# A change to a kernel

A Trainium2 kernel in raw Bass. Each change is traced through the code before it is run; then its result is given, and at the end why.

## The inputs

From the reference program:

~~~python
D_MODEL = 1024
BATCH = 1
SEQ = 1024
DEPTH = 1
DEC_BATCH = 8
DEC_SEQ = 1
PAST_LEN = 1024
PAGE_SIZE = 128
HEAD_DIM = 64
H_A = 8
KV_A = 2
G_A = H_A // KV_A
H_B = 8
WINDOW_A = 128
DILATIONS = ((128, 1), (512, 4), (2048, 16))
WINDOW_B = 2048
BLOCK = 128
BAND = 128
ROT_DIM = HEAD_DIM // 4
ROPE_THETA = 500000.0
Q_A = H_A * HEAD_DIM
K_A = KV_A * HEAD_DIM
Q_B = H_B * HEAD_DIM
D_MIX = Q_A + Q_B
D_IN = Q_A + 2 * K_A + 3 * Q_B
SPLITS = (Q_A, Q_A + K_A, Q_A + 2 * K_A, Q_A + 2 * K_A + Q_B, Q_A + 2 * K_A + 2 * Q_B)
PEER_HEADS = 8
PEER_QDIM = 256
N_KEYS = 128
N_EXPERTS = N_KEYS * N_KEYS
PEER_TOPK = 16
PEER_CHUNK = 128
EPS = 1e-6
kernel_name = 'hymba_swa_sink_dilated_peer_step'
_drawn_inputs = setup_inputs
def setup_inputs(seed: int = 0) -> dict:
    key = jax.random.key(seed)
    ks = jax.random.split(key, 17)
    nrm = lambda k, shape, scale: scale * jax.random.normal(k, shape, jnp.float32)
    w_a_buf = min(WINDOW_A, PAST_LEN)
    w_b_buf = min(WINDOW_B, PAST_LEN)
    return {
        'x_prompt': nrm(ks[0], (BATCH, SEQ, D_MODEL), 1.0),
        'x_sample': nrm(ks[1], (DEC_BATCH, DEC_SEQ, D_MODEL), 1.0),
        'cache_swa_kv': nrm(ks[2], (DEPTH, DEC_BATCH, w_a_buf, 2, KV_A, HEAD_DIM), 1.0),
        'cache_dil_kv': nrm(ks[3], (DEPTH, DEC_BATCH, w_b_buf, 2, H_B, HEAD_DIM), 1.0),
        'attn_norm': 1.0 + nrm(ks[4], (DEPTH, D_MODEL), 0.02),
        'w_in': nrm(ks[5], (DEPTH, D_MODEL, D_IN), D_MODEL ** -0.5),
        'sinks': nrm(ks[6], (DEPTH, H_A), 0.5),
        'out_norm_a': 1.0 + nrm(ks[7], (DEPTH, Q_A), 0.02),
        'out_norm_b': 1.0 + nrm(ks[8], (DEPTH, Q_B), 0.02),
        'w_out': nrm(ks[9], (DEPTH, D_MIX, D_MODEL), D_MIX ** -0.5),
        'ffn_norm': 1.0 + nrm(ks[10], (DEPTH, D_MODEL), 0.02),
        'peer_w_q': nrm(ks[11], (DEPTH, D_MODEL, PEER_HEADS * PEER_QDIM), D_MODEL ** -0.5),
        'peer_sub_keys': nrm(ks[12], (DEPTH, PEER_HEADS, 2, N_KEYS, PEER_QDIM // 2), (PEER_QDIM // 2) ** -0.5),
        'peer_u': nrm(ks[13], (DEPTH, N_EXPERTS, D_MODEL), D_MODEL ** -0.5),
        'peer_v': nrm(ks[14], (DEPTH, N_EXPERTS, D_MODEL), PEER_HEADS ** -0.5),
        'final_norm': 1.0 + nrm(ks[15], (D_MODEL,), 0.02),
    }
def setup_inputs(seed=0):
    import zlib
    import numpy as np
    out = dict(_drawn_inputs(seed))
    spreads = {}
    factors = {'sinks': 6.324,
     'out_norm_a': 10.429,
     'out_norm_b': 10.375,
     'ffn_norm': 10.481,
     'final_norm': 8.112}
    for name, (base, spread) in spreads.items():
        noise = np.random.default_rng([zlib.crc32(name.encode()), seed]).standard_normal(out[name].shape)
        drawn = base * np.exp(spread * noise) if base else spread * noise
        out[name] = jnp.asarray(drawn.astype(out[name].dtype))
    for name, factor in factors.items():
        out[name] = (out[name] * factor).astype(out[name].dtype)
    return out
~~~

## The kernel

This version passes the check below. Parts that the changes do not touch are left out, as marked.

~~~python
from contextlib import ExitStack
import concourse.bass as bass
from concourse import mybir
F32 = mybir.dt.float32
U32 = mybir.dt.uint32
I32 = mybir.dt.int32
ALU = mybir.AluOpType
ACT = mybir.ActivationFunctionType
AX_X = mybir.AxisListType.X
P = 128
D = 1024
NT = 8
NS = 8
KD = D // P
# ... lines 15 to 27 left out
GROUPS = ((0,), (1, 2), (3, 4), (5, 6), (7, SAMPLE))
ORDER = tuple(t for g in GROUPS for t in g)
OI = {t: i for i, t in enumerate(ORDER)}
RU, RV = 6, 7
ROWS = 3
# ... lines 33 to 39 left out
GROUP_OF = {t: g for g, group in enumerate(GROUPS) for t in group}
PARTS = tuple((c, half) for c in CHUNKS for half in range(2))
EARLY = 1
HELD = [("kva", 0)] + [x for x in PARTS if x[0] not in ("kva", "kb")]
LAST = len(GROUPS) - 1
W_LOADS = [[("in", 0, ("kva", 1)), ("out", 0, (1, 0))], [("in", 0, ("kb", 0)), ("out", 0, (1, 1))],
# ... lines 46 to 72 left out
    for c, half in PARTS:
# ... lines 74 to 107 left out
def sample_stages():
# ... lines 109 to 111 left out
    out += [("ssc", 0, 0, 1, 1.5, 0.0), ("ssm", 0, 0, 1, 0.0, 2.5), ("sse", 0, 0, 1, 0.0, 0.0),
            ("ssd", 0, 0, 1, 0.0, 1.5), ("spr", 0, 0, 1, 1.5, 0.0), ("spe", 0, 0, 1, 0.0, 0.0)]
    out += [("spv", r, 0, 2, 2.2, 0.0) for r in range(NS)]
    out += [("sod", 0, 0, 1, 0.0, 2.0), ("sfo", 0, 0, 1, 1.8, 0.0), ("so", 0, 0, 1, 0.0, 1.2)]
# ... lines 116 to 127 stand in the diff
    keys = 0.4 * len(group)
    def scores(h):
        out = []
# ... lines 131 to 164 left out
def pick_u(p):
    if p < AHEAD:
        return ("f", p)
    if p < AHEAD + NS:
        return ("s", p - AHEAD)
    if p < NT * P + NS:
        return ("f", p - NS)
    return None
def pick_v(p):
    return pick_u(p - LAG) if p >= LAG else None
def section_of(p):
    last = pick_u(p - 1) if p else None
# ... lines 177 to 181 left out
def tile_of(pick):
    return SAMPLE if pick[0] == "s" else pick[1] // P
# ... lines 184 to 190 left out
def times_of(s):
    kind, a, b = s[:3]
    sample = SAMPLE in (a, b) if kind in ("ze", "z") else a == SAMPLE
    n = a + 1 if kind in ("s", "sm", "se", "p", "pe", "v") else 0
    first = n == 1
# ... lines 196 to 224 left out
def merged(queues):
    queues = [list(q) for q in queues]
    spread = (1.0, SPREAD)
# ... lines 228 to 235 left out
SPREAD = 1.8
SLACK = 2.0
HOP = 0.15
def filled(first, second):
    taken = second.index(("z", ("kb", 1), GROUPS[EARLY][-1])) + 1
    lines, known, out = (first, second), ({}, {}), []
    for line, inputs in zip(lines, known):
        at = places_in(line)
        inputs.update({n: inputs_of(n, line, at) for n in range(len(line))})
    ends, free, next_ = ({}, {}), {}, [0, 0]
# ... lines 246 to 259 left out
        for on, time in times_of(lines[i][n]):
            now = free[on] = max(now, free.get(on, 0.0)) + time
        ends[i][n] = now
# ... lines 263 to 267 left out
def inputs_of(n, stages, places):
    s = stages[n]
    kind, a, b = s[:3]
    def at(*key):
        return [places[key]] if key in places else []
    def last(*kinds):
        return [m for m in range(n) if stages[m][0] in kinds][-1:]
    def items(k, back):
        before = [m for m in range(n) if stages[m][0] == k]
        return before[-back:-back + 1] if back > 1 else before[-1:]
# ... lines 278 to 294 stand in the diff
        return at("sm", a, b)
    if kind == "p":
        return at("se", a, b) + items("pe", two) + (items("vo", 2) if a == 0 else []) + (last("zv") + last("hv") + last("ng") if b == 0 else [])
# ... lines 298 to 317 left out
    if kind == "gd":
        return at("ge", a, b)
    return {
        "xq": last("nt") + (last("v") if a % 2 else []), "xg": at("xq", a, 0),
# ... lines 322 to 329 stand in the diff
def weights_of(n):
    s = BASE[n]
    if s[0] == "z" and s[2] == GROUPS[GROUP_OF[s[2]]][0]:
        chunks = [("in", GROUP_OF[s[2]], s[1])]
# ... lines 334 to 346 left out
    kind, g, part = chunk
# ... lines 348 to 352 left out
BASE = [s for phase in PHASES for s in (filled(*phase) if phase[-1] == projection_stages(EARLY) else merged(phase))]
AT = places_in(BASE)
# ... lines 355 to 357 left out
class Planner:
# ... lines 359 to 368 left out
        self.part_end, self.begins = {}, {}
# ... lines 370 to 379 left out
        self.ends = {}
        self.landed, self.sent, self.dma, self.pool = {}, 0, 0.0, 0.0
# ... lines 382 to 430 left out
    def pick_line(self, e):
        out = []
        for p in range(PLACES):
            ended, before, final = section_of(p), section_of(p - 1) if p else None, final_at(p)
            if e == "DVE":
                out += [("dot", p, 1.34)] if pick_u(p) is not None else []
                out += [("arg", ended, 0.85)] if ended is not None else []
                out += [("gate", before, 0.3)] if before is not None else []
                out += [("weigh", p, 1.4)] if pick_v(p) is not None else []
                out += [("fsum", final, 1.4)] if final is not None else []
# ... lines 441 to 446 stand in the diff
            else:
                out += [("weigh", p, 1.85)] if pick_v(p) is not None else []
# ... lines 449 to 491 left out
        pick = pick_v(p)
        return ("s", 0) if pick[0] == "s" else ("f", pick[1] // TOPK)
# ... lines 494 to 501 stand in the diff
                    n = self.given[need[1]]
                    return self.part_end.get((n, 0))
                return 0.0
            if kind == "tanh":
# ... lines 506 to 508 left out
            if kind == "fsum":
                last = max((q for q in self.on_pe if self.on_pe[q] and OI[tile_of(pick_v(q))] <= OI[p]), default=None)
# ... lines 511 to 541 left out
        for kind, q, time in self.picks[e][self.pick[e]:self.pick[e] + 40]:
# ... lines 543 to 552 left out
    def send(self):
# ... lines 554 to 566 left out
        if older is None:
            last = AT["z", HELD[3 if k == "u" else -1], GROUPS[EARLY][-1]]
# ... lines 569 to 583 left out
        self.landed[g] = self.dma + 1.6
        self.sent += 1
        if k == "v":
            at = self.landed[g]
# ... lines 588 to 590 left out
    def plan(self):
        while True:
# ... lines 593 to 595 left out
            for e in ENGINES:
# ... lines 597 to 600 left out
                first = None
                if stage is not None:
                    n = self.parts[e][self.base[e]][0]
                    first = (max(now, stage), 0 if self.by[n] <= self.place() else 2, "stage")
                if pick is not None:
                    at = max(now, pick)
                    other = (at, 1, "pick")
                    first = other if first is None else min(first, other)
# ... lines 609 to 633 left out
        for kind, p, _ in self.picks["DVE"][self.pick["DVE"]:]:
# ... lines 635 to 639 left out
        for kind, x in self.order[e]:
# ... lines 641 to 646 left out
    def in_time(self):
        at = [(self.part_end[n, len(times_of(s)) - 1], 0, n, ("stage", s)) for n, s in enumerate(BASE)]
# ... lines 649 to 657 left out
Z_ITEMS = [(s[1][0], s[2]) for s in BASE if s[0] == "z" and s[1][1]]
# ... lines 659 to 682 left out
PE_ORD = {p: i for i, p in enumerate(PE_PLACES)}
# ... lines 684 to 692 left out
def build(nc, x_all, xT_all, cache_swa, cache_dil, w_in, sinks, w_out, w_q, keys, peer_u, peer_v, ident, gain_cols,
          ffn_gain, final_gain, rope_cs, mask_b, mask_a, mask_sb, mask_sa, iota16, eye8, eye_tok, head_mask, h_rows,
          y_p, y_s, swa_p, dil_p, swa_s, dil_s):
    with ExitStack() as ctx:
        def sb(name, shape, dt=F32):
            return ctx.enter_context(nc.sbuf_tensor(name, shape, dt))
        def pb(name, shape):
            return ctx.enter_context(nc.psum_tensor(name, shape, F32))
        def sem(name):
            return ctx.enter_context(nc.semaphore(name))
        def need(eng, s, n):
            if n > 0:
                eng.wait_ge(s, n)
        def scratch(name, shape):
            return nc.dram_tensor(name, shape, F32, kind="Internal").ap()
# ... lines 708 to 720 left out
        T = sb("T", [P, 2, KD * WIDE])
        qT = sb("qT", [P, 2, KD, P])
        S = sb("S", [P, D + 256])
        PT = sb("PT", [P, 10, P])
        o_all = sb("o_all", [P, D])
        accs = sb("accs", [P, ROWS, D])
        hb = sb("hb", [P, ROWS, D])
# ... lines 728 to 737 left out
        diag = sb("diag", [P, 4, P])
        idn = sb("idn", [P, P])
        gcol = sb("gcol", [P, 2, KD])
# ... lines 741 to 744 left out
        tok8 = sb("tok8", [64, 8])
# ... lines 746 to 799 left out
        hT = [T[:, g % 2, 0:KD * width_of(group)].rearrange("p (k n) -> p k n", k=KD)
# ... lines 801 to 810 left out
        def h_of(t):
            return S[0:NS, 0:D] if t == SAMPLE else hb[:, t % ROWS, :]
        def zbuf_of(c, t):
            return (early_zbuf if GROUP_OF[t] == EARLY else zbuf)[ZBUF[c, t] % 2]
        def sums_of(g, j):
# ... lines 816 to 825 stand in the diff
            i, w = HELD.index(part), COLS[part[0]][1]
            if i == 0:
                return vRf[:, 6144:6144 + 4 * w]
            return (uRf if i < 4 else vRf)[:, 2048 * ((i - 1) % 3):2048 * ((i - 1) % 3) + 4 * w]
        def columns(t):
            return slice(P * PLACE_IN_GROUP[t], P * PLACE_IN_GROUP[t] + rows_of(t))
# ... lines 832 to 846 left out
        s_pB, s_pA = PTf[:, 320:584], PTf[:, 584:720]
        s_own = PTf[0:8, 720:736].rearrange("p (s n) -> p s n", s=2)
        s_pTn = PTf[:, 736:864].rearrange("p (s n) -> p s n", s=2)
        s_o = o_all[0:8, :]
        VBf = VB[:, :, :].rearrange("p t n -> p (t n)")
        s_rows = VBf[0:NS, 0:2 * HEADS * KEYS]
        s_pairs = VBf[0:64, 2048:2048 + 2 * KEYS]
        s_max, s_nm = s_small[:, 0:2], s_small[:, 2:4]
# ... lines 855 to 861 stand in the diff
        c2_in = sem("c2_in")
        keys_in = sem("keys_in")
# ... lines 864 to 866 left out
        x_in = [sem(f"x_in{i}") for i in range(ROWS)]
# ... lines 868 to 871 left out
        y_out = [sem(f"y_out{i}") for i in range(ROWS)]
# ... lines 873 to 893 left out
        a_te = sem("a_te")
        a_pv = sem("a_pv")
        a_rd = sem("a_rd")
        a_o = sem("a_o")
# ... lines 898 to 900 left out
        n_t = sem("n_t")
        n_T = sem("n_T")
        o_mm = sem("o_mm")
        o_x2 = sem("o_x2")
        o_sq = sem("o_sq")
# ... lines 906 to 911 stand in the diff
        k_ev = sem("k_ev")
        r_top = sem("r_top")
# ... lines 914 to 923 left out
        u_used = sem("u_used")
# ... lines 925 to 940 left out
        s_bT = sem("s_bT")
        s_bTe = sem("s_bTe")
# ... lines 943 to 945 left out
        s_out = sem("s_out")
# ... lines 947 to 950 left out
        Z_UPTO = [sum(len(CHUNKS) * len(GROUPS[i]) for i in range(g + 1)) for g in range(len(GROUPS))]
# ... lines 952 to 958 left out
        def _(sp):
            def chunk_of(part):
                c, half = part
# ... lines 962 to 966 left out
            def load_weights(b, i):
                kind, g, part = W_LOADS[b][i]
                if i:
                    was, wg, wpart = W_LOADS[b][i - 1]
                    if was == "in":
                        sp.wait_ge(z_mm, Z_PARTS[wpart, GROUPS[max(wg, EARLY)][-1]])
                    elif was == "out":
                        sp.wait_ge(o_mm, 2 * OI[GROUPS[wg][-1]] + wpart[0] + 1)
# ... lines 975 to 987 left out
            for b in range(4):
                for i in range(len(W_LOADS[b]) - 1):
                    at = user_of(W_LOADS[b][i])
                    kind, g, part = W_LOADS[b][i + 1]
                    if kind == "out" and g == LAST and part[0] == 0:
                        at = ("sfo", 0, 0)
                    next_load.setdefault(at, []).append((b, i + 1))
            def load_xT(t):
                sp.dma_start(xT_flat[t], xT_all[:, D * t:D * t + KD * rows_of(t)]).then_inc(xT_in[t], 16)
            def load_x(t):
                need(sp, y_out[t % ROWS], 16 * (t // ROWS))
                if t == GROUPS[EARLY][-1]:
                    sp.wait_ge(x_mm, EARLY + 1)
                sp.dma_start(accs[:, t % ROWS, :], x_all[t * P:(t + 1) * P, :]).then_inc(x_in[t % ROWS], 16)
            def load_sample_x():
                sp.wait_ge(n_s, OI[SAMPLE] + 1)
# ... lines 1004 to 1010 left out
            def store_z(c, t):
                rows = slice(t * P, (t + 1) * P)
# ... lines 1013 to 1021 left out
                elif c == "kb":
                    slot = ZBUF[c, t] % 2
                    sp.wait_ge(z_rope, ROPED[c, t] + 1)
                    sp.dma_start(dil_p[rows, 0:512], zbuf_of(c, t)).then_inc(zb_out[slot], 16)
                elif c == "vb":
                    sp.wait_ge(z_ev, ZI[c, t] + 1)
                    sp.dma_start(dil_p[rows, 512:1024], VB[:, t, :]).then_inc(row_out, 16)
# ... lines 1029 to 1033 left out
            def wait_zbuf(g):
                last = Z_ITEMS[Z_UPTO[g] - 1]
                for slot in range(2):
                    need(sp, zb_out[slot], 16 * stores_of(slot, last))
            def store_x2():
                sp.wait_ge(o_x2, OI[SAMPLE] + 1)
                sp.dma_start(x2_scr, s_x).then_inc(x2_out, 16)
            def store_h():
                sp.wait_ge(o_h, OI[SAMPLE] + 1)
                sp.dma_start(h_scr, S[0:NS, 0:D]).then_inc(h_out, 16)
            def load_sample_acc():
                i = OI[SAMPLE]
                sp.wait_ge(x2_out, 16)
                sp.wait_ge(y_out[i % ROWS], 16 * (i // ROWS))
                sp.dma_start(accs[0:NS, i % ROWS, :], x2_scr).then_inc(x_in[i % ROWS], 16)
            def store_y(t):
                i = OI[t]
                sp.wait_ge(f_y, i + 1)
                if t == SAMPLE:
                    sp.dma_start(y_s, accs[0:NS, i % ROWS, :]).then_inc(y_out[i % ROWS], 16)
                else:
                    sp.dma_start(y_p[t * P:(t + 1) * P, :], accs[:, i % ROWS, :]).then_inc(y_out[i % ROWS], 16)
# ... lines 1056 to 1186 left out
            for i in range(ROWS):
                sp.wait_ge(y_out[i], 16 * len(ORDER[i::ROWS]))
# ... lines 1189 to 1191 left out
        def _(pool):
            def ring_slot_free(free, entry, depth):
                if entry >= depth:
                    who = free[entry - depth]
                    if free is U_FREE:
                        pool.wait_ge(u_used, who)
# ... lines 1198 to 1232 left out
        def _(pe):
            seen = {"ze": 0, "zv": 0, "ox": 0, "hv": 0, "ng": 0, "ke": 0, "sm": 0, "pe": 0, "vo": 0}
            def z(part, t):
# ... lines 1236 to 1243 left out
                if t == GROUPS[g][0] and g != EARLY:
                    if g < EARLY and part in HELD:
                        pe.wait_ge(held_in[HELD.index(part)], 16)
                    else:
                        pe.wait_ge(wt_in[b], 16 * (j + 1))
# ... lines 1249 to 1254 stand in the diff
                    need(pe, z_ev, i - 1)
                for k in range(4):
                    m = pe.matmul((acc if g == EARLY else pS)[0:R, 512 * (i % 2):512 * (i % 2) + w],
                                  xT[t][:, 4 * half + k, :], weights[:, k * w:(k + 1) * w], start=(half == 0 and k == 0),
                                  stop=(half == 1 and k == 3), skip_group_check=True)
                m.then_inc(z_mm, 1)
            def square_sums(g):
                if g != EARLY:
                    need(pe, a_o, seen["vo"])
                for j, t in enumerate(GROUPS[g]):
                    R, n = rows_of(t), KD
                    pe.wait_ge(x_sq, OI[t] + 1)
# ... lines 1267 to 1270 left out
            def z_transposes(c, t):
                i = ZT[c, t]
# ... lines 1273 to 1285 stand in the diff
                m.then_inc(zt_mm, 1)
            def scores(t, a):
                A, p, par = 8 * t + a, a // 2, a % 2
                rows = slice(64 * par, 64 * par + 64)
                if a == 0:
# ... lines 1291 to 1296 stand in the diff
                    pe.matmul(pS[:, base:base + P], qT[rows, 0, 4 + p, :], KTB[rows, p, 0:P], start=True, stop=True)
                    pe.matmul(pS[:, base + 256:base + 384], qT[rows, 0, p, :], kTA[rows, 0, :],
# ... lines 1299 to 1314 left out
            def prob_transposes(t, a):
                A, par = 8 * t + a, a % 2
                pe.wait_ge(a_exp, A + 1)
                if a == 0:
                    need(pe, zt_ev, seen["zv"])
                    need(pe, h_T, seen["hv"])
# ... lines 1321 to 1333 stand in the diff
            def values(t, a):
                A, p, par = 8 * t + a, a // 2, a % 2
                cols = slice(p * P + par * HD, p * P + par * HD + HD)
                pe.wait_ge(a_te, A + 1)
# ... lines 1338 to 1350 left out
            def norm_transposes(t):
                R = rows_of(t)
# ... lines 1353 to 1359 stand in the diff
                at = [W_AT["out", g, (half, part)] for part in range(2)]
                for b, j in at:
                    pe.wait_ge(wt_in[b], 16 * (j + 1))
                pe.wait_ge(n_T, OI[t] + 1)
                need(pe, o_x2, OI[t])
                need(pe, a_max, seen["sm"])
                for k in range(KD):
                    b = at[k // 4][0]
                    m = pe.matmul(pS[0:R, half * 512:(half + 1) * 512], hT[g][:, k, columns(t)],
                                  wbuf[:, b, k % 4 * 512:(k % 4 + 1) * 512], start=(k == 0), stop=(k == KD - 1))
                m.then_inc(o_mm, 1)
            def h_transposes(t):
                R = rows_of(t)
# ... lines 1373 to 1380 stand in the diff
                b, j = W_AT["q", g, i // 2]
                if i % 2 == 0:
                    pe.wait_ge(wt_in[b], 16 * (j + 1))
                if i == 0:
                    pe.wait_ge(h_T, sum(len(x) for x in GROUPS[:g + 1]))
                    pe.wait_ge(a_o, HEADS)
# ... lines 1387 to 1391 left out
            def key_scores(g, i):
# ... lines 1393 to 1396 left out
                for t in GROUPS[g]:
                    s, R = PLACE_IN_GROUP[t], rows_of(t)
                    m = pe.matmul(pA[0:R, s * P:(s + 1) * P], qTs[:, columns(t)], keysT[:, i, :], start=True, stop=True)
                m.then_inc(k_mm, 1)
# ... lines 1401 to 1406 stand in the diff
                pe.transpose(pS[0:64, 512:640], s_sc[:, 2, :], idn[:, :])
                pe.transpose(pS[0:64, 640:648], s_scn[0:8, 1, :], idn[0:8, 0:8]).then_inc(s_sT, 1)
            def sample_probs():
# ... lines 1410 to 1420 stand in the diff
                if r == 0:
                    pe.wait_ge(s_bTe, 1)
                    pe.matmul(pS[0:64, 0:512], s_pTn[0:8, 0, :], s_newB[:, 1, :], start=True, stop=False)
                    pe.matmul(pS[0:64, 512:640], s_pTn[0:8, 1, :], s_newA[:, P:256], start=True, stop=False)
                pe.wait_ge(sv_in, 64 * (r + 1))
                pe.matmul(pS[0:64, 0:512], s_pT[:, 0, c], s_v[:, 0, :], start=False, stop=False)
                pe.matmul(pS[0:64, 0:512], s_pT[:, 1, c], s_v[:, 1, :], start=False, stop=last)
                pe.matmul(pS[0:64, 512:640], s_pT[:, 2, c], s_vA, start=False, stop=last).then_inc(s_pv, 1)
            def sample_fold():
# ... lines 1430 to 1436 stand in the diff
                v = pick_v(p)
                t, entry = tile_of(v), V_ENTRY[p]
                upto, own = pe_through(t)
                first, last = PE_ORD[p] == upto - own, PE_ORD[p] == upto - 1
                if first:
                    if PE_ORD[p] == 0:
                        pe.wait_ge(z_ev, Z_UPTO[EARLY])
# ... lines 1444 to 1494 left out
        def _(act):
            seen = {"z": 0, "nt": 0, "s": 0, "v": 0, "p": 0, "r1": 0}
            def copy(out, in_, scale=1.0):
                return act.activation(out, in_, ACT.Copy, scale=scale)
# ... lines 1499 to 1505 left out
            def z_out(c, t):
# ... lines 1507 to 1509 left out
                act.wait_ge(x_rs, GROUP_OF[t] + 2)
                g = rs[0:R, t:t + 1]
                if c == "vb" and t != SAMPLE:
                    copy(VB[:, t, :], src, g).then_inc(z_ev, 1)
# ... lines 1514 to 1523 left out
                elif c == "kva" and t != SAMPLE:
# ... lines 1525 to 1527 left out
                    copy(dst[:, 0:P], src[:, 0:P], g).then_inc(z_ev, 1)
                else:
                    copy(dst[0:R, 0:w], src, g).then_inc(z_ev, 1)
            def z_transposed(c, t):
                i = ZT[c, t]
                act.wait_ge(zt_mm, i + 1)
                if c == "kva":
                    if t >= NEAR:
                        need(act, a_s, seen["s"])
                    copy(kTA[:, t % NEAR, :], turned_at(c, t)[:, 0:P]).then_inc(zt_ev, 1)
# ... lines 1538 to 1540 left out
                else:
                    half = 0 if c == "qa" else 4
# ... lines 1543 to 1545 left out
                copy(out, turned_at(c, t).rearrange("p (b n) -> p b n", b=4)).then_inc(zt_ev, 1)
            def softmax(t, a):
                A, par, h = 8 * t + a, a % 2, a // 2 + 4 * (a % 2)
# ... lines 1549 to 1556 left out
            def probs_out(t, a):
                A, par = 8 * t + a, a % 2
                act.wait_ge(a_t, A + 1)
                if a == 0:
# ... lines 1561 to 1572 stand in the diff
                b = par if t == 0 else 0
                src = values_of(t, a)
                act.wait_ge(a_pv, A + 1)
# ... lines 1576 to 1582 left out
                copy(o_all[:, p * HD + par * 256:p * HD + par * 256 + HD], src[:, 64:128],
                     arden[:, b, 1:2]).then_inc(a_o, 1)
            def norm(t):
                R = rows_of(t)
                if t == SAMPLE:
                    act.wait_ge(s_out, 1)
                need(act, a_t, seen["p"])
                act.wait_ge(a_o, seen["v"])
# ... lines 1591 to 1594 left out
            def norm_scale(t):
                R = rows_of(t)
                act.wait_ge(n_sq, OI[t] + 1)
                act.wait_ge(n_rs, OI[t] + 1)
                for half in range(2):
                    c = slice(512 * half, 512 * half + 512)
                    m = copy(S[0:R, c], o_all[0:R, c], rsn[0:R, half:half + 1])
                m.then_inc(n_s, 1)
            def norm_gain(t):
# ... lines 1604 to 1610 stand in the diff
                act.wait_ge(o_x2, OI[t] + 1)
                need(act, n_t, seen["nt"])
                act.activation(S[0:R, 0:D], x2_of(t), ACT.Square, accum_out=ssh[0:R, 0:1]).then_inc(o_sq, 1)
            def h_transposed(t):
                g, R = GROUP_OF[t], rows_of(t)
# ... lines 1616 to 1623 stand in the diff
                need(act, k_mm, n)
                w = width_of(GROUPS[g])
                copy(qTs[:, 0:w], pA[:, 0:w]).then_inc(q_ev, 1)
# ... lines 1627 to 1647 left out
                act.activation(s_den[:, 2:3], s_sink[:, :], ACT.Exp, bias=s_nm[:, 1:2]).then_inc(s_exp, 1)
            def sample_pT():
                act.wait_ge(s_bT, 1)
# ... lines 1651 to 1658 stand in the diff
                act.activation(gl[:, 1, 0:n], gl[:, 0, 0:n], ACT.Tanh, scale=GELU_C).then_inc(g_th, 1)
            def spread(p):
# ... lines 1661 to 1667 left out
            def final_squares(t):
                i, R = OI[t], rows_of(t)
                act.wait_ge(f_acc, i + 1)
                junk = hb[0:R, t % ROWS, :]
# ... lines 1672 to 1678 stand in the diff
                    square(s[1])
                elif kind == "ze":
                    z_out(s[1], s[2])
# ... lines 1682 to 1714 left out
        def _(dve):
# ... lines 1716 to 1736 left out
            def x_gain(t):
# ... lines 1738 to 1740 left out
                dve.wait_ge(x_sq, OI[t] + 1)
                gain = gcol[:, 0, :].unsqueeze(2).broadcast_to([P, KD, R])
                dve.tensor_tensor(xT[t], xT[t], gain, ALU.mult).then_inc(x_g, 1)
            def x_scale(g):
# ... lines 1745 to 1749 left out
                rsqrt(rs[:, cols], ss[:, cols], D, P, len(GROUPS[g])).then_inc(x_rs, 1)
            def rope(c, t):
# ... lines 1752 to 1759 left out
                sin = rcs[0:R, t:t + 1, 8:16].broadcast_to([R, heads, 8])
# ... lines 1761 to 1768 left out
                dve.tensor_tensor(hi, tmp[2], tmp[3], ALU.add).then_inc(z_rope, 1)
            def maxima(t, a):
                A, par, h = 8 * t + a, a % 2, a // 2 + 4 * (a % 2)
# ... lines 1772 to 1797 left out
                dve.tensor_scalar(anm[:, b, :], amax[:, b, :], -1.0, None, ALU.mult).then_inc(a_max, 1)
            def denominators(t, a):
                A = 8 * t + a
# ... lines 1801 to 1807 left out
            def norm(t):
                R = rows_of(t)
                dve.wait_ge(n_sq, OI[t] + 1)
                rsqrt(rsn[0:R, :], ssn[0:R, :], 512, R, 2).then_inc(n_rs, 1)
            def residual(t):
# ... lines 1813 to 1815 left out
                else:
                    dve.wait_ge(x_in[t % ROWS], 16 * (t // ROWS + 1))
                dve.wait_ge(o_mm, 2 * (OI[t] + 1))
                dve.tensor_tensor(x2_of(t), x2_of(t), pS[0:R, :], ALU.add).then_inc(o_x2, 1)
            def h_scale(t):
                R = rows_of(t)
                dve.wait_ge(o_sq, OI[t] + 1)
                rsqrt(rsh[0:R, :], ssh[0:R, :], D, R, 1)
            def h_rows(t):
# ... lines 1825 to 1828 left out
                dve.scalar_tensor_tensor(h_of(t), x2_of(t), rsh[0:R, 0:1], hgain[0:R, :], ALU.mult,
                                         ALU.mult).then_inc(o_h, 1)
# ... lines 1831 to 1855 left out
            def rank_sums(u, R):
                first, second = topv[0:R, u, 0, :], topv[0:R, u, 1, :]
# ... lines 1858 to 1950 left out
            def sample_maxima():
# ... lines 1952 to 1961 left out
                dve.tensor_scalar(s_nm, s_max, -1.0, None, ALU.mult).then_inc(s_maxed, 1)
            def sample_divide():
# ... lines 1964 to 1969 left out
                dve.tensor_scalar(s_pA[R64, :], s_pA[R64, :], s_rden[:, 1:2], None, ALU.mult).then_inc(s_prob, 1)
            def sample_own_columns():
# ... lines 1972 to 1974 left out
                dve.tensor_tensor(s_od[:, 0:512].rearrange("p (a b d) -> p a b d", a=2, b=4),
                                  pS[R64, 512:640].rearrange("p (a d) -> p a d", a=2).unsqueeze(2)
                                  .broadcast_to([64, 2, 4, HD]),
                                  s_hm.rearrange("p (a b d) -> p a b d", a=2, b=4), ALU.mult)
# ... lines 1979 to 1985 stand in the diff
                row = u_ring[:, e % RU, :]
                if u[0] == "s":
                    f = e + 1
                    dve.wait_ge(u_in[f % RU], 16 * (f // RU + 1))
                    dve.tensor_tensor_reduce(row, row, u_ring[:, f % RU, :], 1.0, 0.0, ALU.mult, ALU.add,
# ... lines 1991 to 1997 stand in the diff
                    return dotsT[:, :], gateT[:, :], NS
                t, h = section[1] // HEADS, section[1] % HEADS
                return dots[:, section[1] % 2, :], gates[:, SLOT[t], TOPK * h:TOPK * (h + 1)], TOPK
            def gelu_arg(section):
# ... lines 2002 to 2008 left out
                dve.tensor_tensor(gl[:, 0, 0:n], gl[:, 2, 0:n], x, ALU.mult).then_inc(g_arg, 1)
            def gelu_gate(section):
# ... lines 2011 to 2013 left out
                if section[0] == "f":
                    dve.scalar_tensor_tensor(wv[:, section[1] % 2, :], gl[:, 1, :], 1.0, gl[:, 3, :], ALU.add,
                                             ALU.mult).then_inc(g_w, 1)
# ... lines 2017 to 2019 left out
                dve.tensor_tensor(wz[:, :, :], gl[:, 2, 0:n].unsqueeze(2).broadcast_to([P, NS, 8]),
                                  e8[:, :, :], ALU.mult).then_inc(g_w, 1)
            def weigh(p):
# ... lines 2023 to 2026 left out
                dve.scalar_tensor_tensor(accs[:, t % ROWS, :], v_ring[:, e % RV, :], wv[:, section % 2, j:j + 1],
                                         accs[:, t % ROWS, :], ALU.mult, ALU.add).then_inc(v_dve, 1)
            def final_sum(t):
                i, R = OI[t], rows_of(t)
                upto, own = pe_through(t)
                if t == SAMPLE:
                    dve.wait_ge(x_in[i % ROWS], 16 * (i // ROWS + 1))
                dve.wait_ge(v_pe, upto)
                D_()
                dve.tensor_tensor(accs[0:R, i % ROWS, :], accs[0:R, i % ROWS, :], acc[0:R, :], ALU.add).then_inc(f_acc, 1)
# ... lines 2037 to 2040 left out
            def final_rows(t):
                i, R = OI[t], rows_of(t)
                D_()
                dve.scalar_tensor_tensor(accs[0:R, i % ROWS, :], accs[0:R, i % ROWS, :], rsf[0:R, 0:1], fgain[0:R, :],
                                         ALU.mult, ALU.mult).then_inc(f_y, 1)
# ... lines 2046 to 2106 left out
def tables(np):
# ... lines 2108 to 2119 left out
    rows = np.concatenate([np.arange(896, 1024), np.arange(512, 896, 4), np.arange(0, 512, 16)])
# ... lines 2121 to 2139 left out
def kernel(x_prompt, x_sample, cache_swa_kv, cache_dil_kv, attn_norm, w_in, sinks, out_norm_a, out_norm_b,
# ... lines 2141 to 2169 left out
    for name in _INS:
        a = np.ascontiguousarray(arrays[name])
        feeds[f"in_{name}"] = a
        args.append(nc.dram_tensor(f"in_{name}", a.shape, mybir.dt.from_np(a.dtype), kind="ExternalInput").ap())
    for name, shape in _OUTS:
        args.append(nc.dram_tensor(f"out_{name}", shape, F32, kind="ExternalOutput").ap())
# ... lines 2176 to 2181 left out
~~~

## The check

Each version is built for the chip and then run in the instruction-level simulator with its race detector on. The run must end, and the outputs must be finite and agree with the reference within bounds. A version can fail by a data race, a semaphore race, a deadlock, NaN or inf, wrong values, a read of memory that it has not written, or a refusal by the build. The simulator fills memory that was never written with NaN and refuses most reads of bytes that still belong to an earlier tile.

## Change 1, to the kernel above

~~~diff
--- before.py
+++ after.py
@@ -116,12 +116,13 @@
     return out + norm_stages(SAMPLE)
 def output_stages(g):
     first = [[("o", t, 0, 0, 7.0, 0.0), ("o", t, 1, 0, 7.0, 0.0)] for t in GROUPS[g]]
-    out = list(first[0])
+    out, turn = list(first[0]), []
     for i, t in enumerate(GROUPS[g]):
         after = first[i + 1] if i + 1 < len(first) else [None, None]
-        out += [("ox", t, 0, 2, 0.0, 1.3), after[0], ("os", t, 0, 1, 0.0, 0.0), ("on", t, 0, 1, 0.0, 3.0), after[1],
-                ("oh", t, 0, 0, 0.0, 1.4), ("ht", t, 0, 1, 3.2, 0.0), ("hv", t, 0, 1, 0.0, 0.0)]
-    return [s for s in out if s]
+        out += [("ox", t, 0, 2, 0.0, 1.3)] + turn
+        out += [after[0], ("os", t, 0, 1, 0.0, 0.0), ("on", t, 0, 1, 0.0, 3.0), after[1], ("oh", t, 0, 0, 0.0, 1.4)]
+        turn = [("ht", t, 0, 1, 3.2, 0.0), ("hv", t, 0, 1, 0.0, 0.0)]
+    return [s for s in out + turn if s]
 def ranking_stages(g):
     group = GROUPS[g]
     wide = 3.3 if len(group) == 1 else 3.9
@@ -278,17 +279,17 @@
     two = 2 if kind in ("s", "sm", "p", "pe", "v", "vd") and a == 0 else 1
     early = kind in ("z", "zt") and GROUP_OF[b] == EARLY
     if kind == "z":
-        return at("xg", b, 0) + last("ze") + ([] if early else last("sm") + last("ox"))
+        return at("xg", b, 0) + last("ze") + ([] if early else last("sm") + last("ox") + last("hv") + last("ng"))
     if kind == "ze":
         return at("z", (a, 1), b) + last("zt") + at("xr", GROUP_OF[b], 0)
     if kind == "zt":
-        if early:
-            return at("ze", a, b) + last("zv")
-        return at("ze", a, b) + items("zv", 2) + last("pe") + last("hv") + last("ng")
+        if GROUP_OF[b]:
+            return at("ze", a, b) + last("zv") + ([] if early else last("vo"))
+        return at("ze", a, b) + items("zv", 2)
     if kind == "zv":
         return at("zt", a, b)
     if kind == "s":
-        return (last("zv") + last("ze") if b == 0 else []) + items("sm", two) + items("vo", two) + last("ox")
+        return (last("zv") + last("ze") + last("ng") + last("hv") if b == 0 else []) + items("sm", two) + items("vo", two) + last("ox")
     if kind == "sm":
         return at("s", a, b) + items("p", two) + (last("z") + last("nt") + last("ht") if b == 0 else [])
     if kind == "se":
@@ -322,8 +323,8 @@
         "xm": last("xq") + (last("vo") if a != EARLY else []), "xr": last("xm"),
         "n1": last("vo") + last("so") + last("p"), "n2": last("n1"), "n3": last("n2"), "nt": last("n3") + last("pe"),
         "ng": last("nt"), "o": last("ng") + last("ox") + last("sm"), "ox": last("o"), "os": last("ox") + last("nt"),
-        "on": last("os"), "oh": last("on"), "ht": last("oh") + last("ng") + last("hv"), "hv": last("ht"),
-        "sin": last("v") + last("oh") + last("n3"), "ssc": last("smul") + last("sm"), "ssm": last("ssc"), "sse": last("ssm"),
+        "on": last("os"), "oh": last("on"), "ht": at("oh", a, 0) + last("ox") + last("ng") + last("hv"), "hv": last("ht"),
+        "sin": last("v") + last("oh") + last("n3"), "ssc": last("smul") + last("sm") + last("ng"), "ssm": last("ssc"), "sse": last("ssm"),
         "ssd": last("sse"), "spr": last("ssd") + last("ng"), "spe": last("spr"), "spv": last("spe"), "sod": last("spv"),
         "sfo": last("sod"), "so": last("sfo"), "sr0": last("ke"), "sge": last("sr1"), "sgd": last("sge"),
     }.get(kind, [])
@@ -441,6 +442,8 @@
                 out += [("fscale", final_at(p - 2), 2.8)] if p > 1 and final_at(p - 2) is not None else []
                 out += [("frows", final_at(p - 3), 1.4)] if p > 2 and final_at(p - 3) is not None else []
             elif e == "ACT":
+                if pick_u(p) is not None and pick_u(p)[0] == "f" and pick_u(p)[1] % P == 0:
+                    out.append(("hset", p, 1.2))
                 out += [("tanh", ended, 0.3)] if ended is not None else []
                 out += [("diag", p, 0.42)] if pick_v(p) is not None and pick_v(p)[0] == "f" else []
                 out += [("fsq", final, 1.3)] if final is not None else []
@@ -494,8 +497,17 @@
     def ready_pick(self, e):
         while self.pick[e] < len(self.picks[e]):
             kind, p, _ = self.picks[e][self.pick[e]]
+            if kind == "hset":
+                t = tile_of(pick_u(p))
+                rows = (AT["oh" if t else "hv", t, 0], 0)
+                if rows not in self.part_end or p and ("dot", p - 1) not in self.ends:
+                    return None
+                return max(self.part_end[rows] + HOP, self.ends["dot", p - 1] if p else 0.0)
             if kind == "dot":
-                return self.landed.get(("u", p))
+                first = p - pick_u(p)[1] % P if pick_u(p)[0] == "f" else 0
+                if ("u", p) not in self.landed or ("hset", first) not in self.ends:
+                    return None
+                return max(self.landed["u", p], self.ends["hset", first])
             if kind == "arg":
                 need = ("gd", ("g", p[1] // HEADS, p[1] % HEADS)) if p[0] == "f" else None
                 if need:
@@ -816,10 +828,12 @@
             return (pA if g == EARLY else pM)[:, 2 * j:2 * j + 2]
         def turned_at(c, t):
             i = ZT[c, t] % 2
-            return pM[:, :] if GROUP_OF[t] == EARLY else pT[:, 512 * i:512 * i + 512]
+            return pM[:, :] if GROUP_OF[t] else hP[:, 512 * i:512 * i + 512]
+        def turns_of(t):
+            return hP if t == 0 else pS
         def values_of(t, a):
             c = 512 * (a % 2) + 256
-            return pT[:, c:c + 128] if t == 0 else pM[:, 0:128]
+            return hP[:, c:c + 128] if t == 0 else pM[:, 0:128]
         def queries_of(t):
             return hb[:, 2, :].rearrange("p (k n) -> p k n", k=KD) if t == GROUPS[EARLY][-1] else qT[:, t % 2, :, :]
         def held(part):
@@ -855,7 +869,7 @@
         s_den, s_rden = s_small[:, 4:7], s_small[:, 7:9]
         acc = pb("acc", [P, D])
         pS = pb("pS", [P, D])
-        pT = pb("pT", [P, D])
+        hP = pb("hP", [P, D])
         pM = pb("pM", [P, 512])
         pA = pb("pA", [P, 512])
         c_in = sem("c_in")
@@ -906,6 +920,7 @@
         o_h = sem("o_h")
         h_t = sem("h_t")
         h_T = sem("h_T")
+        h_set = sem("h_set")
         q_mm = sem("q_mm")
         q_ev = sem("q_ev")
         k_mm = sem("k_mm")
@@ -1249,6 +1264,8 @@
                     if part == PARTS[0]:
                         need(pe, o_x2, seen["ox"])
                         need(pe, a_max, seen["sm"])
+                        need(pe, h_T, seen["hv"])
+                        need(pe, n_T, seen["ng"])
                 if half == 0:
                     if c == CHUNKS[0]:
                         pe.wait_ge(x_g, ORDER.index(t) + 1)
@@ -1273,13 +1290,12 @@
                 if i == 0:
                     pe.wait_ge(c_in, 16 * 3)
                 pe.wait_ge(z_rope, ROPED[c, t] + 1)
-                if GROUP_OF[t] == EARLY:
+                if GROUP_OF[t]:
                     need(pe, zt_ev, i)
+                    if GROUP_OF[t] != EARLY:
+                        need(pe, a_o, seen["vo"])
                 else:
                     need(pe, zt_ev, i - 1)
-                    need(pe, h_T, seen["hv"])
-                    need(pe, a_te, seen["pe"])
-                    need(pe, n_T, seen["ng"])
                 src, out = zbuf_of(c, t), turned_at(c, t)
                 for b in range(1 if c == "kva" else 4):
                     m = pe.transpose(out[:, b * P:(b + 1) * P], src[:, b * P:(b + 1) * P], idn[:, :])
@@ -1291,6 +1307,8 @@
                     pe.wait_ge(z_ev, seen["ze"])
                     pe.wait_ge(zt_ev, seen["zv"])
                     need(pe, o_x2, seen["ox"])
+                    need(pe, n_T, seen["ng"])
+                    need(pe, h_T, seen["hv"])
                 if t == 0:
                     need(pe, a_max, A - 1)
                     base = 512 * par
@@ -1321,13 +1339,13 @@
                     need(pe, n_T, seen["ng"])
                 if t == 0:
                     need(pe, a_o, A - 1)
-                    pe.transpose(pT[:, 512 * par:512 * par + P], S[:, 640 * par:640 * par + P], idn[:, :])
-                    pe.transpose(pT[:, 512 * par + P:512 * par + 2 * P], S[:, 640 * par + 256:640 * par + 384],
+                    pe.transpose(hP[:, 512 * par:512 * par + P], S[:, 640 * par:640 * par + P], idn[:, :])
+                    pe.transpose(hP[:, 512 * par + P:512 * par + 2 * P], S[:, 640 * par + 256:640 * par + 384],
                                  idn[:, :]).then_inc(a_t, 1)
                     return
                 need(pe, a_te, A)
                 for k in range(blocks_of(t)):
-                    pe.transpose(pT[:, k * P:(k + 1) * P], S[:, k * P:(k + 1) * P], idn[:, :])
+                    pe.transpose(pS[:, k * P:(k + 1) * P], S[:, k * P:(k + 1) * P], idn[:, :])
                 for k in range(2):
                     m = pe.transpose(pM[:, 256 + k * P:256 + (k + 1) * P], S[:, D + k * P:D + (k + 1) * P], idn[:, :])
                 m.then_inc(a_t, 1)
@@ -1353,7 +1371,7 @@
                 pe.wait_ge(n_s, OI[t] + 1)
                 need(pe, a_te, seen["pe"])
                 for k in range(KD):
-                    m = pe.transpose(pT[:, k * P:k * P + R], S[0:R, k * P:(k + 1) * P], idn[0:R, 0:R])
+                    m = pe.transpose(turns_of(t)[:, k * P:k * P + R], S[0:R, k * P:(k + 1) * P], idn[0:R, 0:R])
                 m.then_inc(n_t, 1)
             def out_projection(t, half):
                 g, R = GROUP_OF[t], rows_of(t)
@@ -1373,8 +1391,9 @@
                 pe.wait_ge(o_h, OI[t] + 1)
                 need(pe, n_T, seen["ng"])
                 need(pe, h_T, OI[t])
+                need(pe, o_x2, seen["ox"])
                 for k in range(KD):
-                    m = pe.transpose(pT[:, k * P:k * P + R], h_of(t)[:, k * P:(k + 1) * P], idn[0:R, 0:R])
+                    m = pe.transpose(turns_of(t)[:, k * P:k * P + R], h_of(t)[:, k * P:(k + 1) * P], idn[0:R, 0:R])
                 m.then_inc(h_t, 1)
             def queries(g, i):
                 n = 16 * g + i
@@ -1401,6 +1420,7 @@
             def sample_scores():
                 pe.wait_ge(s_mul, NS)
                 need(pe, a_max, seen["sm"])
+                need(pe, n_T, seen["ng"])
                 pe.transpose(pS[0:64, 0:P], s_sc[:, 0, :], idn[:, :])
                 pe.transpose(pS[0:64, P:2 * P], s_sc[:, 1, :], idn[:, :])
                 pe.transpose(pS[0:64, 256:264], s_scn[0:8, 0, :], idn[0:8, 0:8])
@@ -1410,11 +1430,11 @@
                 pe.wait_ge(s_prob, 1)
                 need(pe, n_T, seen["ng"])
                 i64 = idn[0:64, 0:64]
-                pe.transpose(pT[:, 0:64], s_pB[0:64, 0:P], i64)
-                pe.transpose(pT[:, 64:128], s_pB[0:64, P:2 * P], i64)
-                pe.transpose(pT[:, 128:192], s_pA[0:64, 0:P], i64)
-                pe.transpose(pT[0:8, 192:256], s_pB[0:64, 256:264], i64)
-                pe.transpose(pT[0:8, 256:320], s_pA[0:64, P:136], i64).then_inc(s_bT, 1)
+                pe.transpose(pS[:, 0:64], s_pB[0:64, 0:P], i64)
+                pe.transpose(pS[:, 64:128], s_pB[0:64, P:2 * P], i64)
+                pe.transpose(pS[:, 128:192], s_pA[0:64, 0:P], i64)
+                pe.transpose(pS[0:8, 192:256], s_pB[0:64, 256:264], i64)
+                pe.transpose(pS[0:8, 256:320], s_pA[0:64, P:136], i64).then_inc(s_bT, 1)
             def sample_pv(r):
                 c = slice(64 * r, 64 * r + 64)
                 last = r == NS - 1
@@ -1430,7 +1450,7 @@
                 pe.wait_ge(s_dg, 1)
                 pe.wait_ge(c2_in, 16 * (9 + NS))
                 for half in range(2):
-                    m = pe.matmul(pT[0:8, half * 512:(half + 1) * 512], tok8[:, :],
+                    m = pe.matmul(pS[0:8, half * 512:(half + 1) * 512], tok8[:, :],
                                   s_od[:, half * 512:(half + 1) * 512], start=True, stop=True)
                 m.then_inc(s_fold, 1)
             def weigh(p):
@@ -1561,12 +1581,12 @@
                     need(act, z_mm, seen["z"])
                 if t == 0:
                     need(act, a_pv, A - 1)
-                    copy(PT[:, 5 * par:5 * par + 2, :], pT[:, 512 * par:512 * par + 256].rearrange(
+                    copy(PT[:, 5 * par:5 * par + 2, :], hP[:, 512 * par:512 * par + 256].rearrange(
                         "p (b n) -> p b n", b=2)).then_inc(a_te, 1)
                     return
                 need(act, a_pv, A)
                 for b0, b1 in halves_of(blocks_of(t)):
-                    copy(PT[:, b0:b1, :], pT[:, b0 * P:b1 * P].rearrange("p (b n) -> p b n", b=b1 - b0))
+                    copy(PT[:, b0:b1, :], pS[:, b0 * P:b1 * P].rearrange("p (b n) -> p b n", b=b1 - b0))
                 copy(PT[:, 8:10, :], pM[:, 256:512].rearrange("p (b n) -> p b n", b=2)).then_inc(a_te, 1)
             def head_out(t, a):
                 A, p, par = 8 * t + a, a // 2, a % 2
@@ -1604,7 +1624,7 @@
                 g, R = GROUP_OF[t], rows_of(t)
                 act.wait_ge(n_t, OI[t] + 1)
                 for k in range(KD):
-                    m = copy(hT[g][:, k, columns(t)], pT[:, k * P:k * P + R], gcol[:, 1, k:k + 1])
+                    m = copy(hT[g][:, k, columns(t)], turns_of(t)[:, k * P:k * P + R], gcol[:, 1, k:k + 1])
                 m.then_inc(n_T, 1)
             def out_squares(t):
                 R = rows_of(t)
@@ -1616,8 +1636,14 @@
                 act.wait_ge(h_t, OI[t] + 1)
                 for half in range(2):
                     m = copy(hT[g][:, 4 * half:4 * half + 4, columns(t)],
-                             pT[:, 512 * half:512 * half + 512].rearrange("p (b n) -> p b n", b=4)[:, :, 0:R])
+                             turns_of(t)[:, 512 * half:512 * half + 512].rearrange("p (b n) -> p b n", b=4)[:, :, 0:R])
                 m.then_inc(h_T, 1)
+            def rows_to_dot(p):
+                t = tile_of(pick_u(p))
+                act.wait_ge(o_h, OI[t] + 1)
+                act.wait_ge(h_T, 1)
+                need(act, u_used, p)
+                copy(hP[:, :], hb[:, t % ROWS, :]).then_inc(h_set, 1)
             def query_out(g, i):
                 n = 16 * g + i
                 act.wait_ge(q_mm, n + 1)
@@ -1651,8 +1677,8 @@
                 act.wait_ge(s_zero, 1)
                 for k in range(3):
                     copy(s_pT[:, k, :].rearrange("p (r x) -> p r x", x=72)[:, :, 0:8],
-                         pT[:, 64 * k:64 * k + 64].rearrange("p (r x) -> p r x", x=8))
-                copy(s_pTn[0:8, :, :], pT[0:8, 192:320].rearrange("p (s n) -> p s n", s=2)).then_inc(s_bTe, 1)
+                         pS[:, 64 * k:64 * k + 64].rearrange("p (r x) -> p r x", x=8))
+                copy(s_pTn[0:8, :, :], pS[0:8, 192:320].rearrange("p (s n) -> p s n", s=2)).then_inc(s_bTe, 1)
             def tanh(section):
                 n = NS if section[0] == "s" else TOPK
                 act.wait_ge(g_arg, SECTIONS[section] + 1)
@@ -1672,7 +1698,7 @@
                 act.activation(junk, accs[0:R, i % ROWS, :], ACT.Square, accum_out=ssf[0:R, 0:1]).then_inc(f_sq, 1)
             for what, s in PLAN_OF["ACT"]:
                 if what != "stage":
-                    {"tanh": tanh, "diag": spread, "fsq": final_squares}[what](s)
+                    {"tanh": tanh, "diag": spread, "fsq": final_squares, "hset": rows_to_dot}[what](s)
                     continue
                 kind = s[0]
                 if kind == "xq":
@@ -1979,7 +2005,7 @@
                 dve.tensor_tensor(s_od[:, 512:1024], pS[R64, 0:512], s_hm, ALU.mult).then_inc(s_dg, 1)
             def sample_output():
                 dve.wait_ge(s_fold, 1)
-                dve.tensor_copy(s_o, pT[0:8, :]).then_inc(s_out, 1)
+                dve.tensor_copy(s_o, pS[0:8, :]).then_inc(s_out, 1)
             def dot(p):
                 u, e = pick_u(p), U_ENTRY[p]
                 dve.wait_ge(u_in[e % RU], 16 * (e // RU + 1))
@@ -1991,7 +2017,9 @@
                                              dotsT[:, u[1]:u[1] + 1]).then_inc(u_used, 1)
                     return
                 t, section, j = u[1] // P, u[1] // TOPK, u[1] % TOPK
-                dve.tensor_tensor_reduce(row, row, hb[:, t % ROWS, :], 1.0, 0.0, ALU.mult, ALU.add,
+                if u[1] % P == 0:
+                    dve.wait_ge(h_set, OI[t] + 1)
+                dve.tensor_tensor_reduce(row, row, hP[:, :], 1.0, 0.0, ALU.mult, ALU.add,
                                          dots[:, section % 2, j:j + 1]).then_inc(u_used, 1)
             def section_dots(section):
                 if section[0] == "s":
~~~

### Trace

1. Hunks in order.
- `output_stages`: "ht"/"hv" of tile i move behind "ox" of tile i+1.
- `inputs_of`, `pick_line`, `ready_pick`: planner edges and a new ACT pick "hset".
- `turned_at`: pM for every group above 0, hP for group 0. `turns_of`: hP for tile 0, pS otherwise. pT is renamed hP, same shape. New semaphore `h_set`.
- PE: `z` and `scores` gain waits on h_T and n_T. `z_transposes` loses h_T, a_te, n_T and gains a_o. Probability, norm, h and sample transposes and `sample_fold` move to pS. `h_transposes` gains o_x2.
- ACT: readers follow the move. New `rows_to_dot` copies hb into hP.
- DVE: `sample_output` reads pS. `dot` reads hP after `h_set`.

2. Space and legality. acc, pS and hP take 2 banks each, pM and pA 1 each: 8 banks. `copy(hP[:, :], hb[...])` is a 4-byte ScalarE write of 1024 columns; the Trainium skill, "ScalarE: Activation LUTs", allows a free size of 4K in PSUM. The dot has `row` in SBUF and one tensor input in PSUM, within the limit of one in the Trainium skill, "PSUM — Partial Sum Buffer". `sample_fold` writes 512 columns per matmul, one bank each.

3. hP between `rows_to_dot` and `dot`. "hset" is issued where `pick_u(p)[1] % P == 0`: prompt tiles 0 to 7, for which OI[t] = t, so the t-th copy raises `h_set` to t+1 and `dve.wait_ge(h_set, OI[t] + 1)` matches. Both dot branches increment `u_used` once per place, so `need(act, u_used, p)` means all dots at places below p have finished reading hP. Sample dots read only `u_ring`. `act.wait_ge(o_h, OI[t] + 1)` covers the hb row.

4. Is tile 0 finished with hP at the first copy? Tile 0 is group 0 alone. `act.wait_ge(h_T, 1)` is met by `h_transposed(0)`, the last reader. Its `h_t` follows every tile-0 PE write to hP, since ht(0) depends through o, ng and nt on the attention of tile 0. After that `turns_of` and `turned_at` name hP for no tile. Group 0's `z_transposes` are the first writers of hP, two slots guarded by `need(pe, zt_ev, i - 1)`.

5. Reordered output stages, group (1,2): o1a, o1b, ox1, o2a, os1, on1, o2b, oh1, ox2, ht1, hv1, os2, on2, oh2, ht2, hv2.
- ht1 overwrites pS, which holds o2. `need(pe, o_x2, seen["ox"])` waits for `residual(2)`, listed before it.
- o1a overwrites pS after the norm transposes of both tiles. It waits `n_T >= OI[t] + 1 = 2`, which covers only ng1. Could ng2 still be reading? Tile 2's nt/ng come after tile 2's attention; o1a is the risk if "o" of tile 1 directly follows ng2 in BASE. This is taken up in step 8.
- S: os2 writes `S[0:R, 0:D]`; ht1 reads hb, not S. For group (7, SAMPLE) ht7 reads hb; `h_of(SAMPLE)` is S, read by the last ht, after its own oh.
- `hT[g]` columns of tile 1 are rewritten by hv1 after h_t, behind o1b in PE program order.

6. `prob_transposes` for t > 0 now writes `pS[:, k * P:(k + 1) * P]`, the buffer of the scores. It waits `a_exp >= A + 1`, downstream of `maxima`, whose `a_max` is the semaphore that guards pS readers in `out_projection`, `z` and `sample_scores`. So scores A are consumed. The opposite direction: the next `scores(t, a+1)` writes pS while `probs_out` copies `pS[:, b0 * P:b1 * P]` and then increments `a_te`. The diff adds no `a_te` wait in `scores`, only n_T and h_T at a == 0. The t > 0 branch, lines 1299 to 1314, is left out. The planner gives "s" the input `items("vo", two)` with two = 1 for t > 0, the previous "vo". This fits the code: scores use pM, whose `pM[:, 0:128]` is read by `head_out`, so an `a_o` wait is indicated. `a_o` follows `a_pv`, which follows `pe.wait_ge(a_te, A + 1)` in `values`. Even without that wait, `values(t, a)` standing before the next scores on PE holds the queue until `a_te >= A + 1`. The suspicion closes on the order v before s.

7. pM for `z_transposes` of groups 2 to 4. One slot `pM[:, :]`, guarded by `need(pe, zt_ev, i)`. ACT's attention readers of pM: `head_out` (`pM[:, 0:128]`) is covered by `need(pe, a_o, seen["vo"])`; `probs_out` (`pM[:, 256:512]`) precedes it through a_te, a_pv. `sums_of` also places sums in `pM[:, 2j:2j+2]` for g != EARLY, read by `x_scale`. The transpose waits `z_rope >= ROPED + 1`, after `z_out`, which waits `x_rs >= GROUP_OF[t] + 2`. If that count includes this group's `x_scale`, the read is done. In the other direction, `square_sums(g)` precedes the group's zt, and `scores` at a == 0 waits `zt_ev >= seen["zv"]`, as does `prob_transposes`. `square_sums` of a later group follows attention, which waited zt_ev.

8. pS at phase edges. `z` at `PARTS[0]` now waits h_T and n_T; the last `probs_out` before it is covered because ng follows nt, which waits a_te. `norm_transposes(t)` waits `n_s`, which ACT raises after its earlier ng and hv copies in queue order, and `a_te`; a `z_out` reading pS precedes it through `scores` at a == 0 waiting z_ev. For step 5's question: o1a waits only `n_T >= 2`. If ng2 precedes o1a in BASE, o1a at k = 0 writes bank 0 of pS while ACT may still read it for tile 2. The weights entries `("out", 0, (1, 0))` are per group and `output_stages(g)` covers the whole group, so both norms likely come before o1a: nt2, ng2, o1a. PE issues o1a right after nt2. Its printed waits are `wt_in`, `n_T >= 2`, `o_x2 >= 1`, `a_max >= seen["sm"]`; all are met before ng2 runs, since ng2 only starts on `n_t >= 3`. Before the change nt wrote pT, so the gap was harmless. The diff adds `last("ng")` waits to z, scores and sample_scores, none to `out_projection`, whose body is printed whole from `at = ...` to `m.then_inc(o_mm, 1)`. So PE writes `pS[0:R, 0:512]` with no order against `norm_gain(2)` reading `pS[:, k * P:k * P + R]`. The phase list is left out; `PHASES` pairs some work with `merged`, but a stage between ng2 and o1a would need to wait on ng2 on PE to close the gap.

9. Sample path. `sample_probs` waits s_prob, after the scores are read; `sample_pv` waits s_bTe; `sample_fold` waits s_dg, raised by the last pS reader; nt(SAMPLE) follows s_out through `norm`. The last group repeats step 8: o7a waits `n_T >= 8`, ng(SAMPLE) gives 9.

10. Weighing. No build refusal, and the hP protocol is closed by `h_set` and `u_used`. The open fault is step 8: `out_projection` of a group's first tile against `norm_gain` of its second tile in pS, first in group (1,2). It needs only that both norms precede the output stages. The forecast is a data race in PSUM.

Verdict before the run: it fails with a data race (chance of passing: 22 in 100).

### Result

The version failed with a data race.

~~~text
PsumBankConflict: PSUM bank conflict (core 0): Activation READ(pS) and the earlier PE WRITE(pS) both use PSUM bank 2, partitions 0-31, and nothing orders them: the earlier instruction is PE instruction #701 and engine Activation is only synchronized with PE instructions through #693.
Prior Instruction I-9910 :  PE Matmult out=[dt.float32@pS_set:[[1024, 128], [1, 512]]] in=[dt.float32@wbuf_set+7680:[[8192, 128], [1, 512]], dt.float32@T_set+3904:[[4224, 128], [1, 128]]] start_tensor_calc=False stop_tensor_calc=True tile_size=(128, 128) tile_position=(0, 0)  update:S[o_mm]++1
Current Instruction I-15694 : ACT Activation wait:S[n_t]>=3 out=[dt.float32@T_set+2240:[[4224, 128], [1, 128]]] in=[dt.float32@pS_set:[[1024, 128], [1, 128]], 0, dt.float32@gcol_set+8:[[16, 128], [1, 1]], 0] func=ActivationFunctionType.Copy 
~~~

## Trying a fix

Step 8 found this fault. The matmul with `update:S[o_mm]` writes bank 2, the first bank of `pS`, in `out_projection(1, 0)`; the read waiting for `n_t>=3` is `norm_gain(2)`. The projection must wait for every listed "ng", which `seen["ng"]` counts.

~~~diff
--- before.py
+++ after.py
@@ -1380,4 +1380,5 @@
                     pe.wait_ge(wt_in[b], 16 * (j + 1))
                 pe.wait_ge(n_T, OI[t] + 1)
+                need(pe, n_T, seen["ng"])
                 need(pe, o_x2, OI[t])
                 need(pe, a_max, seen["sm"])
~~~

With both norms of a group listed before its projections, the added wait asks for `n_T >= 3` at tile 1 and `n_T >= 9` at tile 7, so `norm_gain` has left `pS`. The planner already gives "o" the input `last("ng")`, and ACT needs no projection to run those gains, so no deadlock is expected. The remaining risk is a second `pS` or `pM` race later in the run, likely in the sample path, hidden until now. Chance of passing: 73 in 100.

The patched version passed the check.

The run confirms that the printed `out_projection` race is gone and that no other fault appears under the simulator; the patched version was not run on a chip. The added `need(pe, n_T, seen["ng"])` cures the fault and keeps the change whole. It holds a first tile's projection until the whole of the second tile's `norm_gain` has finished. The bank rule itself asks this only for accesses to one bank of `pS`, but `n_T` rises only after the last copy. That `seen["ng"]` counts the listed gains rests on left-out lines. The wait `n_T >= OI[t] + 1` kept beside it is likely implied by the new one, since a tile's own gain is listed before its projection. The waits at tile 7 were not tested alone.

## Why change 1 failed

The rule comes from the Trainium skill, "PSUM — Partial Sum Buffer": two engines that access one bank and quadrant need a semaphore between them, whichever tile each works for. Before the change `norm_gain` read pT, a separate tensor, so a wait for the tile's own gain was enough for `out_projection`. A chip can be harmed (not run): that page reports a collision error and wrong reads, and the matmuls can overwrite tile 2's transposes before they are copied.

The trace in hindsight. Step 8 decided it, with the right pair and the right count. One clause there overstates: "all are met before ng2 runs". Nothing printed orders `wt_in` before ng2; what the argument needs is that none of the four waits depends on ng2. The order nt2, ng2, o1a was inferred from left-out phases; the message's #693 and #701 support it, eight matmuls apart. Step 6 rested on the left-out `scores` branch and on a stage order, v before s, that is not printed, and step 7 on a guess about the `x_rs` count; the patched version changes neither place and passes, which settles both for the simulator only. The repeat in step 9 (`n_T >= 8` against 9) is not in the message, which reports only group (1, 2); the same added line covers it in the patched version.

To carry over. When a change folds one PSUM buffer into another, check every moved access against every access of another engine to the same banks and quadrants, in both directions. Here a wait counted for the writer's own tile missed the reader of a later tile of the group, whose stage is listed before the writer.
